# A change to a kernel

A Trainium2 kernel in raw Bass. Each change is traced through the code before it is run; then its result is given, and at the end why.

## The inputs

From the reference program:

~~~python
D_MODEL = 1024
BATCH = 1
SEQ = 512
DEPTH = 2
N_A_LAYERS = DEPTH // 2
N_B_LAYERS = DEPTH - N_A_LAYERS
GLA_HEADS = 4
GLA_DK = D_MODEL // 2 // GLA_HEADS
GLA_DV = D_MODEL // GLA_HEADS
GLA_GATE_RANK = 16
GLA_GATE_NORM = 16.0
GLA_CHUNK = 64
FOX_HEADS = 16
FOX_DH = D_MODEL // FOX_HEADS
FOX_BLOCK = 128
N_EXPERTS = 16
N_GROUPS = 4
EXPERTS_PER_GROUP = N_EXPERTS // N_GROUPS
TOP_K = 2
D_EXPERT = D_MODEL // 2
ALPHA = float((2 * DEPTH) ** 0.25)
BETA = float((8 * DEPTH) ** -0.25)
LN_EPS = 1e-5
RMS_EPS = 1e-6
kernel_name = "yoco_gla_fox_grouped_moe_deepnorm"
_drawn_inputs = setup_inputs
def setup_inputs(seed: int = 0) -> dict:
    key = jax.random.key(seed)
    ks = jax.random.split(key, 24)
    def nrm(k, shape, scale):
        return jax.random.normal(k, shape, jnp.float32) * scale
    HK = GLA_HEADS * GLA_DK
    HV = GLA_HEADS * GLA_DV
    FD = FOX_HEADS * FOX_DH
    s_in = D_MODEL ** -0.5
    x = nrm(ks[0], (BATCH, SEQ, D_MODEL), 1.0)
    gla_w_in = jnp.concatenate([
        nrm(ks[1], (N_A_LAYERS, D_MODEL, 2 * HK), s_in),
        nrm(ks[2], (N_A_LAYERS, D_MODEL, HV), s_in * BETA),
        nrm(ks[3], (N_A_LAYERS, D_MODEL, HV + GLA_GATE_RANK), s_in),
    ], axis=-1)
    gla_w_gk = nrm(ks[4], (N_A_LAYERS, GLA_GATE_RANK, HK), GLA_GATE_RANK ** -0.5)
    gla_b_gk = nrm(ks[5], (N_A_LAYERS, HK), 0.1)
    gla_norm_g = 1.0 + nrm(ks[6], (N_A_LAYERS, GLA_DV), 0.02)
    gla_w_out = nrm(ks[7], (N_A_LAYERS, HV, D_MODEL), (HV ** -0.5) * BETA)
    kv_w = jnp.concatenate([
        nrm(ks[8], (D_MODEL, FD), s_in),
        nrm(ks[9], (D_MODEL, FD), s_in * BETA),
        nrm(ks[10], (D_MODEL, FOX_HEADS), s_in),
    ], axis=-1)
    forget_bias = jax.random.uniform(ks[11], (FOX_HEADS,), jnp.float32, minval=1.0, maxval=4.0)
    fox_w_qg = nrm(ks[12], (N_B_LAYERS, D_MODEL, 2 * FD), s_in)
    fox_w_out = nrm(ks[13], (N_B_LAYERS, FD, D_MODEL), (FD ** -0.5) * BETA)
    router_w = nrm(ks[14], (D_MODEL, N_EXPERTS), s_in)
    router_bias = nrm(ks[15], (N_EXPERTS,), 0.01)
    moe_w_gate = nrm(ks[16], (DEPTH, N_EXPERTS, D_MODEL, D_EXPERT), s_in)
    moe_w_up = nrm(ks[17], (DEPTH, N_EXPERTS, D_MODEL, D_EXPERT), s_in)
    moe_w_down = nrm(ks[18], (DEPTH, N_EXPERTS, D_EXPERT, D_MODEL), (D_EXPERT ** -0.5) * BETA)
    ln_g = 1.0 + nrm(ks[19], (DEPTH, 2, D_MODEL), 0.02)
    ln_b = nrm(ks[20], (DEPTH, 2, D_MODEL), 0.02)
    return {"x": x, "gla_w_in": gla_w_in, "gla_w_gk": gla_w_gk, "gla_b_gk": gla_b_gk,
            "gla_norm_g": gla_norm_g, "gla_w_out": gla_w_out, "kv_w": kv_w,
            "forget_bias": forget_bias, "fox_w_qg": fox_w_qg, "fox_w_out": fox_w_out,
            "router_w": router_w, "router_bias": router_bias, "moe_w_gate": moe_w_gate,
            "moe_w_up": moe_w_up, "moe_w_down": moe_w_down, "ln_g": ln_g, "ln_b": ln_b}
def setup_inputs(seed=0):
    import zlib
    import numpy as np
    out = dict(_drawn_inputs(seed))
    spreads = {}
    factors = {'gla_norm_g': 2.938}
    for name, (base, spread) in spreads.items():
        noise = np.random.default_rng([zlib.crc32(name.encode()), seed]).standard_normal(out[name].shape)
        drawn = base * np.exp(spread * noise) if base else spread * noise
        out[name] = __import__('jax').numpy.asarray(drawn.astype(out[name].dtype))
    for name, factor in factors.items():
        out[name] = (out[name] * factor).astype(out[name].dtype)
    return out
~~~

## The kernel

This version passes the check below. Parts that the changes do not touch are left out, as marked.

~~~python
from contextlib import ExitStack
import concourse.bass as bass
from concourse import mybir
F32 = mybir.dt.float32
F32R = mybir.dt.float32r
BF16 = mybir.dt.bfloat16
I32 = mybir.dt.int32
U32 = mybir.dt.uint32
ALU = mybir.AluOpType
ACT = mybir.ActivationFunctionType
AX = mybir.AxisListType
P = 128
BANK = 512
class Steps:
    def __init__(self, sem):
        self.sem, self.n = sem, 0
    def mark(self, ins):
        self.n += 1
        ins.then_inc(self.sem, 1)
    def settle(self, eng):
        eng.wait_ge(self.sem, self.n)
def yoco_trunk(nc, x, gla_w_in, gla_w_gk, gla_b_gk, gla_norm_g, gla_w_out, kv_w, forget_bias, fox_w_qg,
               fox_w_out, router_w, router_bias, moe_w_gate, moe_w_up, moe_w_down, ln_g, ln_b, out):
    _, S, D = x.shape
    DEPTH, E, _, DE = moe_w_gate.shape
# ... lines 26 to 31 left out
    DH = fox_w_out.shape[1] // H_B
# ... lines 33 to 35 left out
    T = S // P
    TABLES = 6
    K = D // P
    KE = DE // P
# ... lines 40 to 42 left out
    BIG = float(4 * S)
# ... lines 44 to 50 left out
    CHUNKS = 4
    GLA_PIECES = 8
    FOX_PIECES = 10
    gla0, fox0 = 0, GLA_PIECES
# ... lines 55 to 62 left out
    HALF = K * BANK // 2
# ... lines 64 to 68 left out
    for e_ in range(E + 1):
        if e_ < E:
            turns += [("gate", e_), ("up", e_)]
        if e_ >= 1:
# ... lines 73 to 78 stand in the diff
        L, p = (0, n) if n < fox0 else (1, n - fox0)
        return L, p, 2 * p % PAIRED, (2 * p + 1) % PAIRED
    def released_for(n, high):
        L, p, lo_slot, hi_slot = mix_piece(n)
        if p >= (1 if high else 3):
            return before_mix[L] + p - (1 if high else 2)
        return 0
    ctx = ExitStack()
    with ctx:
        def sb(name, shape, dt=F32):
            return ctx.enter_context(nc.sbuf_tensor(name, shape, dt))
        def sem(name):
            return ctx.enter_context(nc.semaphore(name))
# ... lines 92 to 94 left out
        H = sb("resid", [P, T, D])
        hT_hi = sb("featT", [P, K, S], F32R)
        hT_lo = ring_r[:, RING - 1, :].rearrange("p (k n) -> p k n", k=K)
        arena_at = -(-nc.sbuf_base // 32) * 32
# ... lines 99 to 107 left out
        slot1 = sb("slot1", [P, P])
# ... lines 109 to 113 left out
        row_id = sb("row_id", [P, T])
# ... lines 115 to 132 left out
        ps = ctx.enter_context(nc.psum_tensor("ps", [P, 8, BANK], F32))
        def at(off, *dims):
            n = 1
            for d in dims:
                n *= d
            v = arena[:, off:off + n]
            if len(dims) == 2:
                v = v.rearrange("p (a b) -> p a b", a=dims[0])
            if len(dims) == 3:
                v = v.rearrange("p (a b c) -> p a b c", a=dims[0], b=dims[1])
            return v
# ... lines 144 to 159 left out
        cumT = at(6144, S)
        kq = at(10240, 3, 2, S)
        o_hi = nc.alloc_sbuf_tensor_at("o_hi", [P, 8, S], F32R, offset=arena_at + 4 * 10240)[:, :, :]
        v_b = at(14336, T, D)
        o_lo = nc.alloc_sbuf_tensor_at("o_lo", [P, T, D], F32R, offset=arena_at + 4 * 14336)[:, :, :]
        rmin = at(18432, 64)
        rsum = at(18496, 64)
        rinv = at(18560, 64)
        f_log, f_tmp = rmin, rinv
        xg = at(2048, 2, D)
        Hp = at(2048, T, D)
# ... lines 171 to 176 stand in the diff
        spare = hT_hi[:, :, :].rearrange("p k s -> p (k s)")
        onehot = spare[:, 0:2 * BANK].rearrange("p (a n) -> p a n", a=2)
        coneh = spare[:, 2 * BANK:3 * BANK]
        info = spare[:, 3 * BANK:3 * BANK + T * E * 4].rearrange("p (t e c) -> p t e c", t=T, c=4)
        rt = [at(14656 + 64 * n, T, E) for n in range(12)]
        rs = [at(14656 + 64 * 12 + 16 * n, T, GROUPS) for n in range(8)]
        rv = [at(14656 + 64 * 14 + 4 * n, T) for n in range(8)]
        total = at(14656 + 64 * 14 + 32, E)[0:1, :]
# ... lines 185 to 188 left out
        w_free = sem("w_free")
        w_high, w_low = sem("w_high"), sem("w_low")
# ... lines 191 to 195 left out
        proj_done = sem("proj_done")
        ev_act, ev_dve = sem("ev_act"), sem("ev_dve")
# ... lines 198 to 216 left out
        hot, tbl_done, tbl_ev = sem("hot"), sem("tbl_done"), sem("tbl_ev")
        gathered = [sem("gathered0"), sem("gathered1")]
        scattered = [sem("scattered0"), sem("scattered1")]
        xt_done, xt_ev = sem("xt_done"), sem("xt_ev")
        silu_done, hid_done, y_ev = sem("silu_done"), sem("hid_done"), sem("y_ev")
        ht_done, ht_high, ht_ev, xt_high = (sem(n) for n in ("ht_done", "ht_high", "ht_ev", "xt_high"))
        c_copy, c_rank, c_hot, c_tbl, c_idx, c_gat, c_xt, c_xe = (
            sem("cold_" + n) for n in ("copy", "rank", "hot", "tbl", "idx", "gathered", "xt", "xt_ev"))
# ... lines 225 to 230 stand in the diff
        cum_put = [sem("cum_put0"), sem("cum_put1")]
        sc_done, sc_masked, sc_min, p_done, p_norm, pt_done, pt_ev, pv_done, pv_ev = (
# ... lines 233 to 257 left out
        U_FOX = len(units)
# ... lines 259 to 261 left out
        U_PAIRS = len(units)
        PIECE_K, PIECE_Q, PIECE_G = (fox0 + 2, fox0 + 5), (fox0 + 3, fox0 + 6), (fox0 + 4, fox0 + 7)
# ... lines 264 to 271 left out
        for p, t in OUT_ORDER:
            plan("ob", fox0 + 8 + p, (p, t), "dve")
# ... lines 274 to 279 stand in the diff
            return held[-1] if held else None
        def ends_piece(u):
            return all(x_[1] != units[u][1] for x_ in units[u + 1:])
        halves_of = [(u, h) for u in range(U_PAIRS + 2, U_OUT) for h in range(2)]
# ... lines 284 to 299 left out
        def taken(u):
            e = units[u][3]
            return (ev_act if e == "act" else ev_dve), sum(1 for x_ in units[:u + 1] if x_[3] == e)
# ... lines 303 to 307 left out
        TP_X, TP_MIX, TP_RT, TP_L0 = 0, [1], [2, 4], 3
        def turn_bank(turn, t, kk):
            return (2 * t) % 6 + kk if turn == TP_X else kk
        def split_chunk(n, q):
            _, _, lo_slot, hi_slot = mix_piece(n)
            c = slice(q * (K * BANK // CHUNKS), (q + 1) * (K * BANK // CHUNKS))
            return ring[:, lo_slot, c], ring_r[:, hi_slot, c], ring_r[:, lo_slot, c]
# ... lines 315 to 320 left out
        def half_views(L, n):
            slot, c = half_slot(L, n)
            turn = (n % HIGH_HALVES) // 2
            high = high_arena[:, n % 2, :] if turn == 0 else ring_r[:, (4, 5)[turn - 1], c]
# ... lines 325 to 327 left out
        def _(sp):
            for t in range(T):
                sp.dma_start(H[:, t, :], x[0, t * P:(t + 1) * P, :]).then_inc(x_loaded[t], 16)
            def load(slot, src):
                dst = ring[:, slot, :].rearrange("p (k n) -> p k n", k=src.shape[1])
                sp.dma_start(dst, src).then_inc(w_loaded[slot], 16)
            def cols(w, c):
                return w[:, c * BANK:(c + 1) * BANK].rearrange("(k p) n -> p k n", p=P)
            def straight(n0, srcs):
                for m, src in enumerate(srcs):
# ... lines 338 to 355 stand in the diff
                for n in range(HALVES):
                    kind, e = turns[n // 2]
                    h = n % 2
                    if n < 2:
                        sp.wait_ge(w_free, before_moe[L] - 2)
                    elif n < RAW_HALVES:
                        sp.wait_ge(w_free, before_moe[L])
                    else:
                        sp.wait_ge(half_used, half_count(L, n - RAW_HALVES))
# ... lines 365 to 377 left out
            for t in range(T):
                sp.wait_ge(ln_ready, 3 * T + t + 1)
                sp.dma_start(out[0][t * P:(t + 1) * P, :], H[:, t, :]).then_inc(stored, 16)
            sp.wait_ge(stored, 16 * T)
        @block.gpsimd
        def _(pool):
            own = Steps(pool_step)
            last_row = pool.to_reg(S - 1)
            n_const = [0]
            def const(ins):
                n_const[0] += 1
                ins.then_inc(consts, 1)
            def settle():
                pool.wait_ge(consts, n_const[0])
# ... lines 392 to 422 left out
            def inverse_deviation(N, t):
                pool.wait_ge(ln_stats, N * T + t + 1)
                pool.tensor_tensor(ln_r[:, t, 1:2], ln_r[:, t, 0:1], half[:, 0:1], ALU.pow).then_inc(ln_rstd, 1)
            def shift(t):
                pool.wait_ge(lnp_loaded, 64 * DEPTH)
                pool.wait_ge(ln_scaled, t + 1)
                pool.tensor_tensor(H[:, t, :], H[:, t, :], ln_p[:, 1, :], ALU.add).then_inc(ln_ready, 1)
            def layer_norm_rows(N):
                for s in range(T + 1):
                    if s < T:
                        inverse_deviation(N, s)
                    if s >= 1:
                        pool.wait_ge(ln_ready, N * T + s)
# ... lines 436 to 441 left out
            def gather(dst, rows, done):
                pool.sem_inc(moves, 1)
                pool.indirect_dma_start(out=dst, out_offset=None, in_=h_rows,
                                        in_offset=bass.IndirectOffsetOnAxis(ap=rows, axis=0),
                                        bounds_check=last_row, oob_is_err=False).then_inc(done, 16)
            def scatter(src, rows, done):
                pool.sem_inc(moves, 1)
                pool.indirect_dma_start(out=sum_rows, out_offset=bass.IndirectOffsetOnAxis(ap=rows, axis=0),
                                        in_=src, in_offset=None, bounds_check=last_row, oob_is_err=False,
                                        compute_op=ALU.add).then_inc(done, 16)
            def experts(L):
# ... lines 453 to 460 left out
                for e in range(3):
                    pool.wait_ge(tbl_ev, 2 * (E * L + e + 1))
                    if e == 2:
# ... lines 464 to 475 stand in the diff
                        pool.wait_ge(xt_done, 2 * (E * L + e + 2))
                        gather(xg[:, (e + 3) % 2, :], tokv[:, (e + 3) % TABLES, 0:1], gathered[(e + 3) % 2])
                pool.wait_ge(counted, L + 1)
# ... lines 479 to 485 stand in the diff
                            before = pool.value_load(parts[0:1, bass.ds(e, 1)], min_val=0, max_val=6 * E + 1)
                            with pool.Fori(0, 3) as m:
# ... lines 488 to 500 left out
                with pool.Else():
                    pool.nop()
# ... lines 503 to 508 stand in the diff
                if L == DEPTH - 1:
                    shift(T - 1)
# ... lines 511 to 534 left out
        def _(pe):
# ... lines 536 to 545 left out
            def products(o, left, right, k, n_k=K):
                pe.matmul(o, left[0], right[0], start=k == 0, stop=False)
                pe.matmul(o, left[0], right[1], start=False, stop=False)
                return pe.matmul(o, left[1], right[0], start=False, stop=k == n_k - 1)
            def hT_block(k, cols):
                return hT_hi[:, k, cols], hT_lo[:, k, cols]
            def unit(u, frees=0, ks=range(K)):
                kind, piece, blk, _ = units[u]
                if ks[0] == 0 and bank_before(u) is not None:
                    pe.wait_ge(*taken(bank_before(u)))
# ... lines 556 to 560 left out
                for k in ks:
                    if first and k % (K // CHUNKS) == 0:
                        pe.wait_ge(w_low, CHUNKS * piece + k // (K // CHUNKS) + 1)
                    if kind in ("qa", "ka", "qb", "kb", "gb"):
                        f = slice(blk % 4 * P, (blk % 4 + 1) * P)
                        mm = products(o, (w_hi[:, k, f], w_lo[:, k, f]), hT_block(k, slice(0, S)), k)
                    elif kind == "ob":
# ... lines 568 to 571 left out
                        mm = products(o, left, (w_hi[:, k, :], w_lo[:, k, :]), k)
                    else:
                        t = blk[1]
                        mm = products(o, hT_block(k, slice(t * P, (t + 1) * P)), (w_hi[:, k, :], w_lo[:, k, :]), k)
                if ks[-1] == K - 1:
                    mm.then_inc(proj_done, 1)
                    if frees:
                        marker(frees)
            def marker(frees):
                pe.matmul(ps[:, 7, BANK - 2:BANK], ident[:, :], ident[:, 0:2], start=True, stop=True
                          ).then_inc(w_free, frees)
            def narrow(t, w):
                n = 2 * w.shape[3]
                for k in range(K):
                    for m, part in enumerate(hT_block(k, slice(t * P, (t + 1) * P))):
# ... lines 587 to 626 left out
            def experts(L):
# ... lines 628 to 637 left out
                def turn_rows(src, done):
                    for kk in range(2):
# ... lines 640 to 642 left out
                        mm.then_inc(done, 1)
                def hidden_of(e):
                    return xgT[:, 0, :, 0:BANK] if e == E - 1 else hidT
# ... lines 646 to 649 left out
                def wide(o, left, kind, e):
                    for h in range(2):
                        n = half_of(kind, e, h)
                        pe.wait_ge(half_low, half_count(L, n))
                        _, high, low = (v.rearrange("p (k f) -> p k f", k=K // 2) for v in half_views(L, n))
                        for m in range(K // 2):
                            k = h * (K // 2) + m
                            rows = slice(k * P, (k + 1) * P)
                            mm = products(o, (left[:, 0, rows], left[:, 1, rows]), (high[:, m, :], low[:, m, :]), k)
                        mm.then_inc(half_used, 1)
                def down(e):
                    for h in range(2):
                        n = half_of("down", e, h)
                        pe.wait_ge(half_low, half_count(L, n))
                        _, high, low = (v.rearrange("p (k f) -> p k f", k=KE // 2) for v in half_views(L, n))
                        for m in range(KE // 2):
                            k = h * (KE // 2) + m
# ... lines 667 to 673 stand in the diff
                pe.wait_ge(rt_ready, L + 1)
                for e in range(3):
                    pe.wait_ge(hot, E * L + e + 1)
                    if e:
                        pe.wait_ge(tbl_ev, 2 * (E * L + e))
                    table(e, onehot[:, e % 2, :]).then_inc(tbl_done, 1)
                pe.wait_ge(gathered[0], 16 * (8 * L + 1))
                turn_rows(xg[:, 0, :], xt_done)
                for e in range(E + 1):
# ... lines 683 to 692 left out
                    if e == E - 1:
                        pe.wait_ge(ht_ev, E * L + e)
                        pe.wait_ge(hid_done, E * L + e + 1)
# ... lines 696 to 702 stand in the diff
                        pe.wait_ge(hid_done, E * L + e + 1)
                        turn_hidden(hid).then_inc(ht_done, 1)
                    if e + 3 < E:
                        pe.wait_ge(hot, E * L + e + 4)
                        pe.wait_ge(tbl_ev, 2 * (E * L + e + 3))
                        table(e + 3, onehot[:, (e + 3) % 2, :]).then_inc(tbl_done, 1)
                pe.wait_ge(counted, L + 1)
# ... lines 710 to 715 stand in the diff
                            before = pe.value_load(parts[0:1, bass.ds(e, 1)], min_val=0, max_val=6 * E + 1)
                            w_gate, w_up, w_down = (
                                ring[:, slot, :].rearrange("p (k n) -> p k n", k=k)
                                for slot, k in zip(COLD_SLOTS, (K, K, KE)))
                            with pe.Fori(0, 3) as m:
# ... lines 721 to 739 left out
                                for b in range(2):
                                    for k in range(KE):
                                        mm = pe.matmul(ps[:, 4 + b, :], chidT[:, k * P:(k + 1) * P],
                                                       w_down[:, k, b * BANK:(b + 1) * BANK],
# ... lines 744 to 750 left out
                        pe.nop()
                    pe.nop()
# ... lines 753 to 758 stand in the diff
                transpose_tile(TP_X, t, H)
            pe.wait_ge(par_low, 1)
            pe.wait_ge(tp_dve, 2 * T)
            for k in range(K):
                mm = products(ps[0:RANK, 6, :], (gkf[:, k, 0, :], gkf[:, k, 1, :]), hT_block(k, slice(0, S)), k)
# ... lines 764 to 784 left out
            for s in (ev_act, ev_dve):
                pe.wait_ge(s, sum(1 for x_ in units[:U_GLA_TAIL] if x_[3] == ("act" if s is ev_act else "dve")))
            decay_sums(0)
            for h in range(H_A):
# ... lines 789 to 815 left out
                for t in range(T):
# ... lines 817 to 820 left out
                    mm = pe.matmul(bank, att[:, t, :], mix[:, t, h * DV:(h + 1) * DV], start=True, stop=False,
                                   skip_group_check=True)
# ... lines 823 to 853 left out
            def scores(s):
# ... lines 855 to 858 left out
                for a in range(2):
                    if s:
                        pe.wait_ge(sc_min, 2 * (s - 1) + a + 1)
                    rows = slice(a * DH, (a + 1) * DH)
# ... lines 863 to 874 left out
            def values(p):
# ... lines 876 to 880 left out
                for n in range(T):
                    for a in range(2):
                        c = p * P + a * DH
                        mm = pe.matmul(ps[a * DH:(a + 1) * DH, VALUE, n * P:S], v_b[:, n, c:c + DH],
                                       prob_t[:, a, n, n * P:S], start=n == 0, stop=n == T - 1,
                                       skip_group_check=True)
# ... lines 887 to 907 left out
        def _(act):
            own = Steps(act_step)
# ... lines 910 to 930 left out
            def split(n, chunks=range(CHUNKS)):
                L, p, lo_slot, _ = mix_piece(n)
                for q in chunks:
                    if q == 0:
                        act.wait_ge(w_loaded[lo_slot], 16 * landed[n])
                        if released_for(n, True):
                            act.wait_ge(w_free, released_for(n, True))
                    w, high, _ = split_chunk(n, q)
                    act.copy(high, w).then_inc(w_high, 1)
            def take_tile(turn, t):
                for kk in range(2):
                    act.wait_ge(tp_done, 8 * turn + 2 * t + kk + 1)
                    act.copy(hT_hi[:, 4 * kk:4 * kk + 4, t * P:(t + 1) * P],
                             ps[:, turn_bank(turn, t, kk), :].rearrange("p (k n) -> p k n", k=4)).then_inc(tp_act, 1)
            def take(u):
# ... lines 946 to 950 left out
                if kind == "qa":
                    ins = act.copy(q_a[:, blk, :], src)
                elif kind == "va":
                    ins = act.copy(mix[:, blk[1], blk[0] * BANK:(blk[0] + 1) * BANK], src)
                elif kind == "vb":
                    ins = act.copy(v_b[:, blk[1], blk[0] * BANK:(blk[0] + 1) * BANK], src)
                elif kind == "qb":
                    if blk >= 3:
                        act.wait_ge(sc_done, 8 * (blk - 2))
                    ins = act.mul(kq[:, blk % 3, 1, :], src, -float(DH) ** -0.5)
                elif kind == "gb":
                    if blk >= 2:
                        act.wait_ge(o_gated, blk - 1)
                    ins = act.activation(gate_b[:, blk % 2, :], src, ACT.Tanh, scale=0.5)
# ... lines 965 to 998 left out
            def high_half(L, n):
# ... lines 1000 to 1006 left out
                w, high, _ = half_views(L, n)
                act.copy(high, w).then_inc(half_high, 1)
            def experts(L):
# ... lines 1010 to 1012 left out
                def take_rows(e):
                    for kk in range(2):
                        act.wait_ge(xt_done, 2 * (E * L + e) + kk + 1)
                        act.copy(xgT[:, e % 2, 0, kk * BANK:(kk + 1) * BANK], ps[:, kk, :]).then_inc(xt_high, 1)
# ... lines 1017 to 1020 left out
                for t in range(T):
                    act.wait_ge(h_scaled, T * L + t + 1)
                    act.dma_start(sum_rows[t * P:(t + 1) * P, :], H[:, t, :]).then_inc(sums_begun, 16)
                take_rows(0)
                def take_hidden(e):
                    act.wait_ge(ht_done, E * L + e + 1)
                    dst = xgT[:, 0, 0, 0:BANK] if e == E - 1 else hidT[:, 0, :]
                    act.copy(dst, ps[:, 6, :]).then_inc(ht_high, 1)
                for e in range(E + 1):
# ... lines 1030 to 1045 left out
                        take_hidden(e)
                        high_half(L, half_of("down", e, 1))
# ... lines 1048 to 1056 stand in the diff
                most = act.value_load(counts[0:1, E:E + 1], min_val=0, max_val=S)
                with act.If(most > P):
                    with act.Fori(0, E) as e:
                        n_rows = act.value_load(counts[0:1, bass.ds(e, 1)], min_val=0, max_val=S)
                        with act.If(n_rows > P):
# ... lines 1062 to 1066 left out
                            with act.Fori(0, 3) as m:
                                c = before + m
                                for kk in range(2):
                                    act.wait_ge(c_xt, c * 2 + kk + 1)
                                    act.copy(cxgT[:, kk * BANK:(kk + 1) * BANK], ps[:, kk, :]).then_inc(c_xe, 1)
# ... lines 1072 to 1076 left out
                                act.copy(cyb[:, 0:BANK], ps[:, 4, :]).then_inc(c_ya, 1)
# ... lines 1078 to 1085 left out
                if L == DEPTH - 1:
                    for t in range(T):
                        act.wait_ge(ln_centred, t + 1)
                        act.wait_ge(ln_rstd, (2 * L + 1) * T + t + 1)
                        act.mul(H[:, t, :], H[:, t, :], ln_r[:, t, 1:2]).then_inc(ln_scaled, 1)
# ... lines 1091 to 1121 left out
            def exps(h):
                b = h % 2
                for m in range(2):
# ... lines 1125 to 1129 left out
                    for dst, part, sign in ((e_bc, 0, 1.0), (k_inv, 0, -1.0), (k_end, 1, 1.0)):
                        act.activation(dst[:, b, cols].rearrange("p (t n) -> p t n", t=2), src[:, :, part, :],
                                       ACT.Exp, scale=sign).then_inc(bc_exp, 1)
            exps(0)
            for h in range(H_A):
                if h + 1 < H_A:
                    exps(h + 1)
                split(gla0 + 5, range(h, h + 1))
# ... lines 1138 to 1142 left out
                                   accum_out=ssq[:, t * H_A + h:t * H_A + h + 1]).then_inc(sq_done, 1)
            tail(0)
# ... lines 1145 to 1153 stand in the diff
            own.mark(act.activation(f_tmp, f_tmp, ACT.Exp, scale=-1.0))
            own.settle(act)
            act.activation(f_tmp, f_tmp, ACT.Ln, bias=1.0).then_inc(fl_ln, 1)
            for p in range(2):
                for t in range(T):
                    take(U_FOX + T * p + t)
                if p == 1:
                    act.wait_ge(cum_done, 1)
                    act.copy(cumT[0:H_B, :], ps[0:H_B, VALUE, :]).then_inc(cum_ev, 1)
                split(fox0 + 2 + p)
            def part_high(p):
# ... lines 1165 to 1167 left out
                act.copy(pair_high(p).rearrange("p (t n) -> p t n", t=T), pair_tokens(v_b, p)).then_inc(o_high, 1)
# ... lines 1169 to 1209 left out
        def _(dve):
            own = Steps(dve_step)
# ... lines 1212 to 1219 left out
            def split(n, chunks=range(CHUNKS)):
                for q in chunks:
                    dve.wait_ge(w_high, CHUNKS * n + q + 1)
                    w, high, low = split_chunk(n, q)
                    dve.tensor_tensor(low, w, high.bitcast(F32), ALU.subtract).then_inc(w_low, 1)
            def low_half(L, n):
                dve.wait_ge(half_high, half_count(L, n))
                w, high, low = half_views(L, n)
                dve.tensor_tensor(low, w, high.bitcast(F32), ALU.subtract).then_inc(half_low, 1)
            def take_tile(turn, t):
                for kk in range(2):
                    dve.wait_ge(tp_act, 2 * (4 * turn + t) + kk + 1)
                    block = slice(4 * kk, 4 * kk + 4), slice(t * P, (t + 1) * P)
                    dve.tensor_tensor(hT_lo[:, block[0], block[1]],
                                      ps[:, turn_bank(turn, t, kk), :].rearrange("p (k n) -> p k n", k=4),
                                      hT_hi[:, block[0], block[1]].bitcast(F32), ALU.subtract).then_inc(tp_dve, 1)
            def take(u):
# ... lines 1237 to 1241 left out
                if kind == "ka":
                    ins = dve.tensor_copy(k_a[:, blk, :], src)
                elif kind == "va":
                    ins = dve.tensor_copy(mix[:, blk[1], blk[0] * BANK:(blk[0] + 1) * BANK], src)
                elif kind == "vb":
                    ins = dve.tensor_copy(v_b[:, blk[1], blk[0] * BANK:(blk[0] + 1) * BANK], src)
                elif kind == "kb":
                    if blk >= 3:
                        dve.wait_ge(sc_done, 8 * (blk - 2))
                    ins = dve.tensor_copy(kq[:, blk % 3, 0, :], src)
                ins.then_inc(ev_dve, 1)
            def statistics(N, t):
                for p in range(2):
                    own.mark(dve.bn_stats(ln_bn[:, t, p, :], H[:, t, p * BANK:(p + 1) * BANK]))
                own.settle(dve)
                do(dve.bn_aggr(ln_mv[:, t, :], ln_bn[:, t, :, :].rearrange("p a b -> p (a b)")))
                dve.tensor_scalar(ln_r[:, t, 0:1], ln_mv[:, t, 1:2], LN_EPS, None, ALU.add).then_inc(ln_stats, 1)
            def centre(N, t):
                dve.wait_ge(lnp_loaded, 32 * (N + 1))
                ins = dve.scalar_tensor_tensor(out=H[:, t, :], in0=H[:, t, :], scalar=ln_mv[:, t, 0:1],
                                               in1=ln_p[:, 0, :], op0=ALU.subtract, op1=ALU.mult)
                if N == 2 * DEPTH - 1:
                    ins.then_inc(ln_centred, 1)
                else:
                    do(ins)
            def scale(N, t):
                dve.wait_ge(ln_rstd, N * T + t + 1)
                if N % 2:
                    dst, src, shift = H[:, t, :], H[:, t, :], ln_p[:, 1, :]
                else:
                    dst, src, shift = (blocks(Hp[:, t, :], K), dealt(H[:, t, :], K),
                                       dealt(ln_p[:, 1, :], K))
                dve.scalar_tensor_tensor(out=dst, in0=src, scalar=ln_r[:, t, 1:2], in1=shift,
                                         op0=ALU.mult, op1=ALU.add).then_inc(ln_ready, 1)
            def tail(L):
# ... lines 1277 to 1292 left out
                def add(t):
                    for p in range(2):
                        u = u0 + 8 + 2 * t + p
                        dve.wait_ge(proj_done, u + 1)
                        hp = H[:, t, p * BANK:(p + 1) * BANK]
# ... lines 1298 to 1391 left out
            def experts(L):
# ... lines 1393 to 1398 left out
                def take_rows(e):
                    for kk in range(2):
                        c = slice(kk * BANK, (kk + 1) * BANK)
                        dve.wait_ge(xt_high, 2 * (E * L + e) + kk + 1)
                        dve.tensor_tensor(xgT[:, e % 2, 1, c], ps[:, kk, :], xgT[:, e % 2, 0, c].bitcast(F32),
                                          ALU.subtract).then_inc(xt_ev, 1)
# ... lines 1405 to 1416 left out
                for e in range(E + 1):
# ... lines 1418 to 1428 left out
                    if e < E:
                        dve.wait_ge(silu_done, E * L + e + 1)
                        dve.wait_ge(half_used, half_count(L, half_of("up", e, 1)))
                        dve.wait_ge(tbl_ev, 2 * (E * L + e + 1))
                        dve.wait_ge(ht_done, E * L + e)
                        dve.scalar_tensor_tensor(out=blocks(hid, KE), in0=dealt(silu, KE),
                                                 scalar=tokg[:, e % TABLES:e % TABLES + 1],
                                                 in1=dealt(ps[:, 3, :], KE),
                                                 op0=ALU.mult, op1=ALU.mult).then_inc(hid_done, 1)
# ... lines 1438 to 1444 left out
                    if e < E:
                        dve.wait_ge(ht_high, E * L + e + 1)
                        pair = xgT[:, 0, :, 0:BANK] if e == E - 1 else hidT
                        dve.tensor_tensor(pair[:, 1, :], ps[:, 6, :], pair[:, 0, :].bitcast(F32),
                                          ALU.subtract).then_inc(ht_ev, 1)
                    if e == E - 1:
                        low_half(L, half_of("down", e, 1))
# ... lines 1452 to 1460 stand in the diff
                with dve.If(most > P):
                    with dve.Fori(0, E) as e:
                        n_rows = dve.value_load(counts[0:1, bass.ds(e, 1)], min_val=0, max_val=S)
                        with dve.If(n_rows > P):
# ... lines 1465 to 1467 left out
                            with dve.Fori(0, 3) as m:
# ... lines 1469 to 1471 left out
                                dve.tensor_scalar(cold_rank[:, :], cold_rank[:, :], -float(P), None,
                                                  ALU.add).then_inc(c_rank, 1)
# ... lines 1474 to 1478 left out
                                dve.tensor_scalar(coneh[:, s * P:(s + 1) * P], slot1[:, :],
                                                  cold_rank[:, s:s + 1], None, ALU.is_equal).then_inc(c_hot, 1)
# ... lines 1481 to 1485 left out
                                dve.scalar_tensor_tensor(out=blocks(chid, KE), in0=dealt(csilu, KE),
                                                         scalar=cold_gate[:, 0:1], in1=dealt(ps[:, 3, :], KE),
                                                         op0=ALU.mult, op1=ALU.mult).then_inc(c_hid, 1)
# ... lines 1489 to 1491 left out
                                dve.tensor_copy(cyb[:, BANK:2 * BANK], ps[:, 5, :]).then_inc(c_yd, 1)
# ... lines 1493 to 1495 left out
                        dve.nop()
                    dve.nop()
# ... lines 1498 to 1516 stand in the diff
            dve.memset(gr_in, 1.0).then_inc(gr_ev, 1)
            z_t = states.rearrange("p a b -> p (a b)").rearrange("p (t n) -> p t n", t=T)
# ... lines 1519 to 1521 left out
            take_tile(TP_X, 0)
            take_tile(TP_X, 1)
            split_narrow(0)
            take_tile(TP_X, 2)
            take_tile(TP_X, 3)
# ... lines 1527 to 1541 left out
            for t in range(T):
                dve.wait_ge(z_ln, t + 1)
                dve.tensor_tensor(gk[:, t, :], gk[:, t, :], z_t[:, t, :], ALU.subtract).then_inc(gk_ready, 1)
# ... lines 1545 to 1549 left out
            def decay(h):
                b = h % 2
                dve.wait_ge(bc_exp, 6 * (h + 1))
                dve.scalar_tensor_tensor(out=q_a[:, h, :], in0=q_a[:, h, :], scalar=float(DK) ** -0.5,
                                         in1=e_bc[:, b, :], op0=ALU.mult, op1=ALU.mult).then_inc(decayed, 1)
                for v in (k_inv, k_end):
                    dve.tensor_tensor(v[:, b, :], v[:, b, :], k_a[:, h, :], ALU.mult).then_inc(decayed, 1)
            dve.wait_ge(*taken(H_A - 1))
            dve.wait_ge(*taken(2 * H_A - 1))
# ... lines 1559 to 1667 left out
            for s in range(T + 1):
                for m in ((0, 1, 2), (3, 4), (5, 6), (7,), ())[s]:
# ... lines 1670 to 1672 left out
                    hp = H[:, t, p * BANK:(p + 1) * BANK]
# ... lines 1674 to 1686 left out
def one_hots4(dve, e, dst, done, ranks, slot1):
    T = ranks.shape[1]
    for s in range(T):
        ins = dve.tensor_scalar(dst[:, s * P:(s + 1) * P], slot1[:, :], ranks[:, s, e:e + 1], None, ALU.is_equal)
# ... lines 1691 to 1711 left out
~~~

## The check

Each version is built for the chip and then run in the instruction-level simulator with its race detector on. The run must end, and the outputs must be finite and agree with the reference within bounds. A version can fail by a data race, a semaphore race, a deadlock, NaN or inf, wrong values, a read of memory that it has not written, or a refusal by the build. The simulator fills memory that was never written with NaN and refuses most reads of bytes that still belong to an earlier tile. The race detector takes semaphore waits and drains, with what follows from them, as order. Queue order serves between TensorE's matmuls and transposes, except in the row-tile case below; on another engine it does not order a compute instruction's write after an earlier compute instruction's read, whatever the distance. It also counts as data races, when nothing orders them, two engines on one PSUM bank and 32-partition quadrant, reads included; two matmuls from different row tiles of one tiling mode into one bank and quadrant; and two Pool instructions in which different Q7 cores both read or both write the same 16 partitions, the cores being counted from each operand's start partition. A wait on an engine's compute instruction covers its earlier compute instructions. Most reads of SBUF or PSUM bytes last written under another tensor's name are refused, padding included.

## Change 1, to the kernel above

~~~diff
--- before.py
+++ after.py
@@ -73,6 +73,8 @@
             turns.append(("down", e_ - 1))
     def half_of(kind, e, h):
         return 2 * turns.index((kind, e)) + h
+    def result_bank(e):
+        return 2 if e == E - 1 else 4
     def half_count(L, n):
         return L * HALVES + n + 1
     def mix_piece(n):
@@ -171,6 +173,11 @@
         hid, silu = at(4096, BANK), at(4608, BANK)
         hidT, high_arena, xgT = hidT_r[:, :, :], high_r[:, :, :], xgT_r[:, :, :, :]
         yb = at(15744, 2, D)
+        y_hi = nc.alloc_sbuf_tensor_at("y_hi", [P, 2, D], F32R, offset=arena_at + 4 * 15744)[:, :, :]
+        y_lo = nc.alloc_sbuf_tensor_at("y_lo", [P, 2, D], F32R, offset=arena_at + 4 * 8192)[:, :, :]
+        tokf, tokc, tile_base = at(18200, 2), at(18208, 2, T), at(18224, T)
+        SCATTERED = E - 2
+        SUM_BANKS = ((0, 1), (6, 7), (4, 5), (2, 3))
         cxg, chid, csilu, chidT = at(2048, D), at(4096, BANK), at(4608, BANK), at(5120, BANK)
         cxgT, cyb = at(6144, D), at(7168, D)
         dummy = at(18000, P)
@@ -225,6 +232,7 @@
         c_gu, c_silu, c_hid, c_ht, c_he, c_y, c_ya, c_yd, c_sca = (
             sem("cold_" + n) for n in ("gate_up", "silu", "hid", "ht", "ht_ev", "y", "y_act", "y_dve", "scattered"))
         h_scaled, sums_begun = sem("h_scaled"), sem("sums_begun")
+        y_low, sum_hot, summed = sem("y_low"), sem("sum_hot"), sem("summed")
         sums_loaded = [sem(f"sums_loaded{n}") for n in range(T)]
         fl_done, fl_z, fl_ln, f_ready, cum_done, cum_ev, cum_stored = (
             sem(n) for n in ("fl_done", "fl_z", "fl_ln", "f_ready", "cum_done", "cum_ev", "cum_stored"))
@@ -274,6 +282,8 @@
         def unit_of(kind, blk):
             return next(u for u, x_ in enumerate(units) if x_[0] == kind and x_[2] == blk)
         def bank_of(u):
+            if U_FOX <= u < U_PAIRS:
+                return (7, 4, 5, 2, 3, 4, 5, 2)[u - U_FOX]
             return (u - U_PAIRS) % 2 if U_PAIRS <= u < U_OUT else 2 + u % 4
         def bank_before(u):
             held = [v for v in range(u) if bank_of(v) == bank_of(u)]
@@ -338,18 +348,18 @@
                     n = n0 + m
                     if n == 1:
                         sp.wait_ge(par_loaded, 16 * 7)
+                    if n == fox0:
+                        load_sums(0)
                     if n in (fox0, fox0 + 1):
                         held = [m for m in range(HALVES) if half_slot(0, m)[0] == mix_piece(n)[2]]
                         sp.wait_ge(half_used, half_count(0, held[-1]))
-                    if n == fox0 + 2:
-                        load_sums(0)
                     if released_for(n, False):
                         sp.wait_ge(w_free, released_for(n, False))
                     load(mix_piece(n)[2], src)
             def load_sums(L):
                 sp.wait_ge(cold_end, L + 1)
                 for done in scattered:
-                    sp.wait_ge(done, 16 * 8 * (L + 1))
+                    sp.wait_ge(done, 16 * (SCATTERED // 2) * (L + 1))
                 for t in range(T):
                     sp.dma_start(H[:, t, :], sum_rows[t * P:(t + 1) * P, :]).then_inc(sums_loaded[t], 16)
             def experts(L):
@@ -464,12 +474,12 @@
                         pool.wait_ge(xt_done, 2 * (E * L + 1))
                     gather(xg[:, e % 2, :], tokv[:, e, 0:1], gathered[e % 2])
                 for e in range(E + 1):
-                    if e >= 1:
+                    if 1 <= e <= SCATTERED:
                         pool.wait_ge(y_ev, 2 * (E * L + e))
                         if e == 1:
                             pool.wait_ge(sums_begun, 16 * T * (L + 1))
                         else:
-                            pool.wait_ge(scattered[e % 2], 16 * (8 * L + (e - 2) // 2 + 1))
+                            pool.wait_ge(scattered[e % 2], 16 * (SCATTERED // 2 * L + (e - 2) // 2 + 1))
                         scatter(yb[:, (e - 1) % 2, :], tokv[:, (e - 1) % TABLES, 1:2], scattered[(e - 1) % 2])
                     if e + 3 < E:
                         pool.wait_ge(tbl_ev, 2 * (E * L + e + 4))
@@ -479,7 +489,7 @@
                 most = pool.value_load(counts[0:1, E:E + 1], min_val=0, max_val=S)
                 with pool.If(most > P):
                     for n in range(2):
-                        pool.wait_ge(scattered[n], 16 * 8 * (L + 1))
+                        pool.wait_ge(scattered[n], 16 * (SCATTERED // 2) * (L + 1))
                     with pool.Fori(0, E) as e:
                         n = pool.value_load(counts[0:1, bass.ds(e, 1)], min_val=0, max_val=S)
                         with pool.If(n > P):
@@ -503,6 +513,11 @@
                 pool.nop()
                 pool.sem_inc(cold_end, 1)
                 for t in range(T):
+                    if L == 0 and t < 2:
+                        for q in (2 * t, 2 * t + 1):
+                            pool.wait_ge(w_high, CHUNKS * fox0 + q + 1)
+                            w, high, low = split_chunk(fox0, q)
+                            pool.tensor_tensor(low, w, high.bitcast(F32), ALU.subtract).then_inc(w_low, 1)
                     inverse_deviation(2 * L + 1, t)
                     if L == DEPTH - 1 and t:
                         shift(t - 1)
@@ -667,7 +682,7 @@
                             rows = slice(k * P, (k + 1) * P)
                             for b in range(2):
                                 c = slice(b * BANK, (b + 1) * BANK)
-                                mm = products(ps[:, 4 + b, :], (hidden_of(e)[:, 0, rows], hidden_of(e)[:, 1, rows]),
+                                mm = products(ps[:, result_bank(e) + b, :], (hidden_of(e)[:, 0, rows], hidden_of(e)[:, 1, rows]),
                                               (high[:, m, c], low[:, m, c]), k, KE)
                         mm.then_inc(half_used, 1)
                 pe.wait_ge(rt_info, 2 * (L + 1))
@@ -696,7 +711,7 @@
                         turn_hidden(hid).then_inc(ht_done, 1)
                     if e >= 1:
                         pe.wait_ge(ht_ev, E * L + e)
-                        if e >= 2:
+                        if 2 <= e < E:
                             pe.wait_ge(y_ev, 2 * (E * L + e - 1))
                         down(e - 1)
                     if e < E - 1:
@@ -710,6 +725,7 @@
                 most = pe.value_load(counts[0:1, E:E + 1], min_val=0, max_val=S)
                 with pe.If(most > P):
                     pe.wait_ge(y_ev, 2 * E * (L + 1))
+                    pe.wait_ge(y_low, 4 * (L + 1))
                     with pe.Fori(0, E) as e:
                         n_rows = pe.value_load(counts[0:1, bass.ds(e, 1)], min_val=0, max_val=S)
                         with pe.If(n_rows > P):
@@ -753,6 +769,23 @@
                 with pe.Else():
                     pe.nop()
                 pe.nop()
+                def gather_sum(t, a):
+                    for b in range(2):
+                        for v in (y_hi, y_lo):
+                            mm = pe.matmul(ps[:, SUM_BANKS[t][b], :], onehot[:, a, t * P:(t + 1) * P],
+                                           v[:, a, b * BANK:(b + 1) * BANK], start=a == 0 and v is y_hi,
+                                           stop=a == 1 and v is y_lo, skip_group_check=True)
+                    return mm
+                pe.wait_ge(sum_hot, 2 * (L + 1))
+                pe.wait_ge(tbl_ev, 2 * E * (L + 1))
+                pe.wait_ge(y_low, 4 * L + 2)
+                for t in range(T - 1):
+                    gather_sum(t, 0)
+                pe.wait_ge(y_low, 4 * (L + 1))
+                for t in range(T - 1):
+                    gather_sum(t, 1).then_inc(summed, 1)
+                gather_sum(T - 1, 0)
+                gather_sum(T - 1, 1).then_inc(summed, 1)
             pe.wait_ge(consts, 17)
             for t in range(T):
                 pe.wait_ge(x_loaded[t], 16)
@@ -1048,9 +1081,11 @@
                     if e >= 1:
                         act.wait_ge(half_used, half_count(L, half_of("down", e - 1, 1)))
                         if e >= 3:
-                            act.wait_ge(scattered[(e - 1) % 2], 16 * (8 * L + (e - 1) // 2))
+                            act.wait_ge(scattered[(e - 1) % 2], 16 * (SCATTERED // 2 * L + (e - 1) // 2))
+                        dst = y_hi if e > SCATTERED else yb
                         for b in range(2):
-                            act.copy(yb[:, (e - 1) % 2, b * BANK:(b + 1) * BANK], ps[:, 4 + b, :]).then_inc(y_ev, 1)
+                            act.copy(dst[:, (e - 1) % 2, b * BANK:(b + 1) * BANK], ps[:, result_bank(e - 1) + b, :]
+                                     ).then_inc(y_ev, 1)
                     if e < E - 1:
                         take_hidden(e)
                 act.wait_ge(counted, L + 1)
@@ -1145,9 +1180,10 @@
             router(0)
             experts(0)
             split(fox0)
-            split(fox0 + 1)
             for t in range(T):
                 take_tile(TP_L0, t)
+                if t == 2:
+                    split(fox0 + 1)
             act.wait_ge(fl_z, 1)
             own.mark(act.activation(f_tmp, f_tmp, ACT.Abs))
             own.settle(act)
@@ -1452,9 +1488,29 @@
                     if e + 3 < E:
                         dve.wait_ge(tbl_done, E * L + e + 4)
                         if e >= 3:
-                            dve.wait_ge(scattered[(e - 3) % 2], 16 * (8 * L + (e - 3) // 2 + 1))
-                        m = (e + 3) % TABLES
+                            dve.wait_ge(scattered[(e - 3) % 2], 16 * (SCATTERED // 2 * L + (e - 3) // 2 + 1))
+                        m, a = (e + 3) % TABLES, (e + 3) % 2
+                        if e + 3 >= SCATTERED:
+                            own.mark(dve.tensor_scalar(tokf[:, a:a + 1], ps[:, 7, 0:1], BIG + 1.0, None, ALU.add))
+                            own.mark(dve.tensor_scalar(tile_base, row_id[:, :], row_id[:, 0:1], -1.0,
+                                                       ALU.subtract, ALU.mult))
                         take_table(tokv[:, m, :], tokg[:, m:m + 1], tbl_ev)
+                        if e + 3 >= SCATTERED:
+                            own.settle(dve)
+                            own.mark(dve.tensor_scalar(tokc[:, a, :], tile_base, tokf[:, a:a + 1], None, ALU.add))
+                    if e == E - 1:
+                        own.settle(dve)
+                        for a in range(2):
+                            for t in range(T):
+                                ins = dve.tensor_scalar(onehot[:, a, t * P:(t + 1) * P], slot1[:, :],
+                                                        tokc[:, a, t:t + 1], None, ALU.is_equal)
+                            ins.then_inc(sum_hot, 1)
+                    if e > SCATTERED:
+                        for b in range(2):
+                            c = slice(b * BANK, (b + 1) * BANK)
+                            dve.wait_ge(y_ev, 2 * (E * L + e - 1) + b + 1)
+                            dve.tensor_tensor(y_lo[:, (e - 1) % 2, c], ps[:, result_bank(e - 1) + b, :],
+                                              y_hi[:, (e - 1) % 2, c].bitcast(F32), ALU.subtract).then_inc(y_low, 1)
                     if e == 3:
                         count_parts(L)
                 most = dve.value_load(counts[0:1, E:E + 1], min_val=0, max_val=S)
@@ -1498,19 +1554,28 @@
                 with dve.Else():
                     dve.nop()
                 dve.nop()
-                if L == 0:
-                    split(fox0)
-                    split(fox0 + 1)
                 N = 2 * L + 1
-                for s in range(T + 1):
-                    if s < T:
-                        dve.wait_ge(sums_loaded[s], 16 * (L + 1))
-                        statistics(N, s)
-                        centre(N, s)
-                        if L == 0:
-                            scale(N, s)
+                def add_sums(t):
+                    dve.wait_ge(sums_loaded[t], 16 * (L + 1))
+                    dve.wait_ge(summed, T * L + t + 1)
+                    for p in range(2):
+                        hp = H[:, t, p * BANK:(p + 1) * BANK]
+                        own.mark(dve.tensor_tensor(hp, hp, ps[:, SUM_BANKS[t][p], :], ALU.add))
+                add_sums(0)
+                for s in range(T):
+                    own.settle(dve)
+                    statistics(N, s)
                     if s >= 1 and L == 0:
                         take_tile(TP_L0, s - 1)
+                    if s + 1 < T:
+                        add_sums(s + 1)
+                    centre(N, s)
+                    if L == 0:
+                        scale(N, s)
+                if L == 0:
+                    take_tile(TP_L0, T - 1)
+                    dve.wait_ge(w_low, CHUNKS * (fox0 + 1))
+                    split(fox0 + 1)
             dve.wait_ge(consts, 17)
             own.mark(dve.tensor_copy(upto_b[:, :], upto[:, :]))
             own.mark(dve.tensor_copy(ones_b[:, :], one[:, :].to_broadcast([P, P])))
~~~

### Trace

1. The hunks, in order.
- `result_bank(e)`: banks 2/3 for expert 15, banks 4/5 for the others.
- Arena: `y_hi` (15744, the `yb` bytes), `y_lo` (8192..10240), `tokf`, `tokc`, `tile_base` (18200..18228), `SCATTERED` = 14, `SUM_BANKS`.
- Semaphores `y_low`, `sum_hot`, `summed`.
- `bank_of`: the eight units from `U_FOX` get banks 7,4,5,2,3,4,5,2.
- SP: `load_sums(0)` moves before piece fox0; scatter counts become 7 per parity.
- Pool: scatters only at e = 1..14; splits the lows of fox0 between LN steps.
- PE: `down` uses `result_bank`; the `y_ev` wait is dropped at e = 16; cold path waits on `y_low`; `gather_sum` is added.
- ACT: the last two results go to `y_hi`; `split(fox0 + 1)` comes after tile 2.
- DVE: `tokf`/`tokc`, sum one-hots, `y_lo`, `add_sums`, reordered LN tail.

2. Scatter counts. Experts 0..13 scatter, seven on each semaphore. ACT at e = 15 waits `scattered[0]` >= 16*(7L+7), which is expert 12, the last reader of `yb` slot 0. At e = 16 it waits `scattered[1]` >= 16*(7L+7), expert 13. Writing `y_hi` over `yb` is therefore ordered. Pool at e = 14 waits on expert 12, count 7L+7, and DVE's largest count (e = 12) concerns expert 9, 7L+5. SP's 16*7*(L+1) equals the total.

3. Bank change in `down`. Does expert 15 overwrite gate/up results in banks 2/3? `down(15)` waits `ht_ev` 16L+16. That follows `ht_done`, hence `hid_done` for expert 15, whose DVE instruction reads bank 3 after `silu_done`. The dropped `y_ev` wait guarded banks 4/5, which expert 15 no longer writes.

4. `y_lo`. The placement of `xgT_r` is left out. If it starts at 6144, as `cxgT` suggests, `y_lo` is xgT slot 1, holding expert 15's rows. DVE's first `y_lo` write is at e = 15, after `half_used` for ("up", 15, 1), so PE has finished reading that slot. Expert 15's hidden uses xgT slot 0. DVE reads bank 4+b only after ACT's `y_ev` for that b, so the two readers do not meet on a bank.

5. Token columns. `tokf` is read from bank 7 before `take_table` raises `tbl_ev`, which guards the bank's next write. The second `tile_base` write (e = 12) follows the `tokc` read of e = 11 on one queue, and queue order alone is not enough. Between them stand `hid_done` 13, PE's transpose, ACT's `ht_high` 13, and DVE's wait on it; that chain covers the read. At e = 15 `own.settle(dve)` precedes the reads of `tokc`. PE's last table read of `onehot` finished before the `tbl_done` wait at e = 12.

6. `gather_sum`. `y_low` >= 4L+2 covers both expert-14 halves and their `y_ev`; 4L+4 covers expert 15. Banks 0/1 are free after `xt_ev`, bank 6 after `ht_ev`, bank 7 after `tbl_ev` 32(L+1), 4/5 and 2/3 after `y_low`. Each bank has one start (a = 0, `y_hi`) and one stop (a = 1, `y_lo`), in PE issue order, which the Trainium skill's PSUM page states is the order in which matmul writes land. `take_tile(TP_L0, t)` overwrites `hT_hi` bytes holding `onehot`, but ACT first waits `tp_done` from transposes issued later on PE. In the cold branch, the end of PE's trip is left out, so its order against the cold readers cannot be settled.

7. Pool's split. It waits `w_high` for chunks 0..3 of fox0. ACT makes these in `split(fox0)` without needing any later LN result. DVE waits `w_low` >= 4*(fox0+1) before adding its own increments, so the two producers on `w_low` are ordered. SP's moved `load_sums` waits `cold_end`, which Pool raises before this loop; no cycle appears.

8. DVE tail. `add_sums(0)`; then s = 0: statistics, `add_sums(1)`, centre, scale; s = 1: statistics, `take_tile(0)`, `add_sums(2)`; s = 3: `take_tile(2)`; afterwards `take_tile(3)`. `own.settle` precedes each `statistics`. Bank 7 is read by `add_sums(1)` before `take_tile(TP_L0, 0)`, so a t = 0 unit that waits for tile 0 finds it empty. Banks 4/5 are read before `take_tile(1)`, and 2/3 before `take_tile(2)`.

9. New bank of unit `U_FOX`: who else writes bank 7 after it? `marker` does: `pe.matmul(ps[:, 7, BANK - 2:BANK], ident[:, :], ident[:, 0:2], start=True, stop=True)`, with no wait. `unit` calls it right after the last product when `frees` is set. Formerly units sat on `2 + u % 4`, banks 2..5, or on 0/1, so bank 7 never held a projection.

10. When does the first fox marker come? `released_for(fox0 + 2, True)` is `before_mix[1] + 1`, so piece fox0 must give one release. ACT needs it in `split(fox0 + 2)`, after takes 0..3. Piece fox0 spans units `U_FOX`..`U_FOX+3`, so the natural marker follows `U_FOX+3`. Its call is left out. A release only after `U_FOX+7` would be harmless, since that unit waits for bank 2's earlier unit `U_FOX+3` to be taken, but nothing printed suggests such a delay.

11. Has the result in bank 7 been taken by then? `U_FOX+1`, `+2`, `+3` use banks 4, 5, 2, whose preceding holders are old GLA units; `bank_before` gives no wait on `U_FOX`. ACT reaches `take(U_FOX + T * p + t)` only after `take_tile` 3, the `fl_z` wait, Abs, Exp and Ln. PE's `U_FOX+3` needs tile 3's features, not those takes. The take of `U_FOX` and the marker are thus unordered.

12. The consequence is a matmul write over columns 510 and 511 of bank 7 on all quadrants, against an engine's read of the whole bank. The Trainium skill's PSUM page says such a pair on one bank and quadrant collides. If the marker lands first, two columns of `v_b` also hold identity values.

13. Ranking. The scatter counts, the `y_lo` reuse, `gather_sum` and the LN tail close. The bank 7 reuse is the one open place, resting on the marker following piece fox0's last unit. The forecast is a PSUM data race between that marker and the evacuation of unit `U_FOX`, with wrong values as the second possibility.

Verdict before the run: it fails with a data race (chance of passing: 38 in 100).

### Result

The version failed with a data race.

~~~text
PsumBankConflict: PSUM bank conflict (core 0): DVE READ(ps) and the earlier PE WRITE(ps) both use PSUM bank 7, partitions 0-31, and nothing orders them: the earlier instruction is PE instruction #2730 and engine DVE is only synchronized with PE instructions through #2705.
Prior Instruction I-4374 :  PE Matmult out=[dt.float32@ps_set+4094:[[4096, 128], [1, 2]]] in=[dt.float32@ident_set:[[128, 128], [1, 2]], dt.float32@ident_set:[[128, 128], [1, 128]]] start_tensor_calc=True stop_tensor_calc=True tile_size=(128, 128) tile_position=(0, 0)  update:S[w_free]++1
Current Instruction I-10945 : DVE TensorCopy wait:S[proj_done]>=33 out=[dt.float32@arena_set+14336:[[18624, 128], [1, 512]]] in=[dt.float32@ps_set+3584:[[4096, 128], [1, 512]]]  update:S[ev_dve]++1
~~~

## Trying a fix

Steps 9 to 11 already found this fault. The PE write at `ps_set+4094` is `marker`'s bank 7, columns 510 and 511. The DVE read at `ps_set+3584` with `proj_done` >= 33 is the take of unit `U_FOX`, which `bank_of` newly puts in bank 7. A repair must keep early fox markers off that unread bank.

~~~diff
--- before.py
+++ after.py
@@ -592,7 +592,7 @@
                     mm.then_inc(proj_done, 1)
                     if frees:
-                        marker(frees)
-            def marker(frees):
-                pe.matmul(ps[:, 7, BANK - 2:BANK], ident[:, :], ident[:, 0:2], start=True, stop=True
+                        marker(frees, 0 if U_FOX <= u < U_PAIRS else 7)
+            def marker(frees, bank=7):
+                pe.matmul(ps[:, bank, BANK - 2:BANK], ident[:, :], ident[:, 0:2], start=True, stop=True
                           ).then_inc(w_free, frees)
             def narrow(t, w):
~~~

Markers of pieces fox0 and fox0 + 1 now write bank 0. Its last readers are the takes of `TP_L0` tile 3, which unit `U_FOX + 3` needs first; its next unit is `U_PAIRS`, a later PE write. No wait is added, so no new cycle arises. Later bank 7 markers likely follow DVE's lows of piece fox0 + 2, made after the take. The risks are a left-out direct `marker` call or bank 0 user, and a hidden second fault. Chance of passing: 77 in 100.

The patched version passed the check.

The run confirms that moving the marker off bank 7 removes the race; the patched version was not run on a chip. The patch cures the fault: the dummy write goes to another bank, and no wait is added. Moving the marker is one repair, not the only one as the text before the patch has it: a wait on PE for the take of unit `U_FOX`, placed before the marker, would also order the pair. It gives up neither an overlap nor a part of the change, but bank 0 must now be free at those markers. That `U_FOX + 3` waits for tile 3's takes rests on left-out lines, and the run did not test piece fox0 + 1's marker alone.

## Why change 1 failed

The deciding rule is in the Trainium skill's PSUM page: two engines on one bank and quadrant must be ordered, whichever columns they touch. Before change 1, `2 + u % 4` put this unit on bank 2, away from the marker. A chip can be harmed: by a collision when the two accesses meet, or by columns 510 and 511 overwritten when the marker lands before the read (not run).

The trace in hindsight. Steps 9 to 12 decided it. Step 11 is wrong on one point: it has the take of `U_FOX` made by ACT, "ACT reaches `take(U_FOX + T * p + t)` only after"; the message shows a DVE TensorCopy updating `ev_dve`. The missing order is the same. Step 10's remark that a release after `U_FOX+7` would be harmless then holds only if one of the units whose takes PE has waited for by then is taken by DVE, and the lines that assign the engines are left out.

Step 10 inferred the marker's place from a left-out call, and the patch covers the markers that `unit` calls for both pieces of those eight units. Step 4 assumed where `xgT_r` lies, and step 6 left the cold branch open. The patched version has the same lines there, and the check reported nothing in them; whether its run entered the cold branch is not shown. Step 13's second possibility, wrong values, was not seen.

To carry over. When a change moves a matmul result to another PSUM bank, list every other user of that bank, dummy matmuls that only raise a semaphore included, and find what orders each one before the result is first written or after it has been read out, or give the dummy a bank that is free at that point.
